# A change to a kernel

A Trainium2 kernel in raw Bass. Each change is traced through the code before it is run; then its result is given, and at the end why.

## The inputs

From the reference program:

~~~python
D_MODEL = 1024
BATCH = 1
SEQ = 1024
DEPTH = 2
N_EVEN = (DEPTH + 1) // 2
N_ODD = DEPTH // 2
DN_ALPHA = (2.0 * DEPTH) ** 0.25
DN_BETA = (8.0 * DEPTH) ** -0.25
RNN_WIDTH = D_MODEL // 2
RNN_HEADS = 8
RNN_HEAD_DIM = RNN_WIDTH // RNN_HEADS
CONV_WIDTH = 4
RG_C = 8.0
MLA_HEADS = 8
MLA_NOPE = 64
MLA_ROPE = 32
MLA_V = 64
MLA_Q_RANK = D_MODEL // 4
MLA_KV_RANK = D_MODEL // 8
MLA_WIDTH = MLA_HEADS * MLA_V
ROPE_THETA = 10000.0
Q_BLOCK = 128
AB_WIDTH = RNN_WIDTH + MLA_WIDTH
AB_IN = RNN_WIDTH + AB_WIDTH + MLA_Q_RANK + MLA_KV_RANK + MLA_ROPE
SSD_INNER = 2 * D_MODEL
SSD_HEAD_DIM = 64
SSD_HEADS = SSD_INNER // SSD_HEAD_DIM
SSD_GROUPS = 4
SSD_STATE = 128
SSD_CHUNK = 128
SSD_CONV_DIM = SSD_INNER + 2 * SSD_GROUPS * SSD_STATE
SSD_IN = SSD_INNER + SSD_CONV_DIM + SSD_HEADS
DEPTH_2 = 1
MIX_WIDTH = D_MODEL
ATTN_WIDTH = MIX_WIDTH // 2
SSM_WIDTH = MIX_WIDTH - ATTN_WIDTH
HEAD_DIM = 64
N_HEADS = ATTN_WIDTH // HEAD_DIM
BLOCK = 128
SSM_GROUP = 16
D_FF = 2816
def setup_inputs(seed=0):
    out = dict(first_inputs(seed))
    for name, value in second_inputs(seed + 1).items():
        if name != "x":
            out[name + "_2"] = value
    return out
def setup_inputs(seed=0):
    import zlib
    import numpy as np
    out = dict(_drawn_inputs(seed))
    spreads = {}
    factors = {'ab_conv_b': 2.693,
     'ab_gate_a_b': 8.0,
     'ab_gate_x_b': 8.0,
     'mla_q_norm': 8.0,
     'mla_kv_norm': 8.0,
     'ssd_conv_b': 4.148,
     'a_re_2': 200.0,
     'b_glu_2': 23.167,
     'ffn2_post_g_2': 3.542,
     'a_im_2': 33.296,
     'log_dt_2': 37.944,
     'b_re_2': 45.32,
     'b_im_2': 46.936,
     'c_re_2': 45.472,
     'c_im_2': 46.256}
    for name, (base, spread) in spreads.items():
        noise = np.random.default_rng([zlib.crc32(name.encode()), seed]).standard_normal(out[name].shape)
        drawn = base * np.exp(spread * noise) if base else spread * noise
        out[name] = __import__('jax').numpy.asarray(drawn.astype(out[name].dtype))
    for name, factor in factors.items():
        out[name] = (out[name] * factor).astype(out[name].dtype)
    return out
~~~

## The kernel

This version passes the check below. Parts that the changes do not touch are left out, as marked.

~~~python
import math
from contextlib import ExitStack
import numpy as np
import concourse.bass as bass
from concourse import mybir
F32 = mybir.dt.float32
F32R = mybir.dt.float32r
I32 = mybir.dt.int32
ALU = mybir.AluOpType
ACT = mybir.ActivationFunctionType
P = 128
SEQ = 1024
D = 1024
KT = D // P
TT = SEQ // P
HALF = 512
RNN = 512
MLA_HEADS, NOPE, ROPE = 8, 64, 32
Q_RANK, KV_RANK = 256, 128
AB_IN = RNN + 1024 + Q_RANK + KV_RANK + ROPE
MLA_SCALE = (NOPE + ROPE) ** -0.5
DN_ALPHA = 4.0 ** 0.25
SSD_INNER, SSD_HEADS, SSD_GROUPS, SSD_P = 2048, 32, 4, 64
HPG = SSD_HEADS // SSD_GROUPS
GW = SSD_INNER // SSD_GROUPS
# ... lines 26 to 29 left out
ATT_HEADS, HD = 8, 64
NEG = -1.0e30
# ... lines 32 to 63 left out
    at = 0
# ... lines 65 to 72 left out
class Steps:
    def __init__(self, eng, sem):
        self.eng, self.sem, self.n, self.i, self.per = eng, sem, 0, None, 0
# ... lines 76 to 79 left out
    def wait(self, mark=None):
        k = self.n if mark is None else mark
        self.eng.wait_ge(self.sem, k if self.i is None else k + self.i * self.per)
    def link(self, ins):
        self(ins)
        self.wait()
    def enter(self, i, per):
        self.i, self.per, self.start = i, per, self.n
    def leave(self, turns):
        assert self.n - self.start == self.per, (self.n - self.start, self.per)
        self.n, self.i = self.start + turns * self.per, None
# ... lines 91 to 94 left out
def _build(nc, ctx, ins, out):
    sems = {}
    def sem(name):
        if name not in sems:
            sems[name] = ctx.enter_context(nc.semaphore(name))
        return sems[name]
    base = 16512
    def at(name, kib, shape, dt=F32):
        return nc.alloc_sbuf_tensor_at(name, shape, dt, offset=base + int(kib * 1024))
# ... lines 104 to 106 left out
    IDENT = at("IDENT", 24, [P, P])
    ONES = at("ONES", 24.5, [P, P])
    GT = at("GT", 25, [P, P])
    LE = at("LE", 25.5, [P, P])
# ... lines 111 to 117 stand in the diff
    ACC = at("ACC", 32, [P, KT, SEQ])
    XH = at("XH", 64, [P, KT, SEQ], F32R)
    XL = at("XL", 96, [P, KT, SEQ], F32R)
    HH = at("HH", 128, [P, KT, SEQ], F32R)
    HL = at("HL", 160, [P, KT, SEQ], F32R)
    T = [at(f"T{k}", 192 + 4 * k, [P, SEQ]) for k in range(3)]
# ... lines 124 to 127 left out
    G = at("G", 128, [P, KT, SEQ])
    Y = at("Y", 160, [P, KT, SEQ])
    RG = [at(f"RG{k}", 64 + 16 * k, [P, 4, SEQ]) for k in range(4)]
    BD = at("BD", 112, [P, 2, 4, P])
    NB = [at(f"NB{k}", 116 + 4 * k, [P, SEQ]) for k in range(3)]
    POSI = at("POSI", 200, [P, SEQ], I32)
    QT = at("QT", 64, [P, 2, SEQ])
# ... lines 135 to 147 stand in the diff
    SYT = at("SYT", 128, [P, TT, GW])
    BT = at("BT", 144, [P, SEQ])
    CT = at("CT", 148, [P, SEQ])
    BTOK = at("BTOK", 152, [P, TT, P])
# ... lines 152 to 154 left out
    XTOK = at("XTOK", 176, [P, TT, GW])
# ... lines 156 to 161 left out
    MQ = at("MQ", 128, [P, 4, SEQ])
    MK = at("MK", 144, [P, 4, SEQ])
    MV = at("MV", 160, [P, TT, 512])
# ... lines 165 to 171 stand in the diff
    GIN = at("GIN", 96, [P, S5_Q, 2, P])
    RMT = at("RMT", 192, [P, S5_Q, S5_N])
# ... lines 174 to 198 left out
    SQP = at("SQP", 156, [P, 2, HALF])
    RP = at("RP", 188, [P, 2, HALF])
    SQQ = [at("SQQ0", 204, [P, HALF]), at("SQQ1", 29.75, [P, HALF])]
    RPRE = T[2]
    PS = [ctx.enter_context(nc.psum_tensor(f"PS{k}", [P, 1024], F32)) for k in range(2)]
    PA = ctx.enter_context(nc.psum_tensor("PA", [P, 1024], F32))
    PB = ctx.enter_context(nc.psum_tensor("PB", [P, 1024], F32))
    XRES = nc.dram_tensor("x_residual", [KT, P, SEQ], F32, kind="Internal").ap()
    CS_D = nc.dram_tensor("ssd_decay_sums", [TT * SSD_HEADS, P], F32, kind="Internal").ap()
# ... lines 208 to 218 left out
    def load_block(sp, b, src, cols=1024, i=None, per=0, kt=KT, view=None):
# ... lines 220 to 222 left out
        for dst, part in (view(WS[:, s]) if view else [(WS[:, s, 0:cols].rearrange("p (k c) -> p k c", k=kt), src)]):
# ... lines 224 to 246 left out
    def half(h):
        return slice(0, SEQ) if h is None else slice(h * HALF, (h + 1) * HALF)
# ... lines 249 to 267 left out
    NORM = {}
# ... lines 269 to 272 left out
    def norm_squares(act, name, x, wait=None, i=None, bufs=T):
        turn, sq0, kts = NORM[name]
# ... lines 275 to 281 left out
    def norm_rstd(act, steps, name, n, eps, i=None, bufs=T):
        turn, sq0, kts = NORM[name]
# ... lines 284 to 286 left out
    def norm_rows(pe, name, i=None, bufs=T):
        turn, sq0, kts = NORM[name]
# ... lines 289 to 298 left out
    def const_pool(pool, st):
# ... lines 300 to 308 left out
        sel = nc.gpsimd.affine_select
        st(sel(out=IDENT[:], in_=IDENT[:], compare_op=ALU.not_equal, fill=1.0, base=0, pattern=[[-1, P]], channel_multiplier=1))
        st(sel(out=CMASK[:], in_=CMASK[:], compare_op=ALU.is_ge, fill=NEG, base=0, pattern=[[-1, P]], channel_multiplier=1))
        st(sel(out=GT[:], in_=ONES[:], compare_op=ALU.is_gt, fill=0.0, base=0, pattern=[[-1, P]], channel_multiplier=1))
        st(sel(out=LE[:], in_=ONES[:], compare_op=ALU.is_ge, fill=0.0, base=0, pattern=[[1, P]], channel_multiplier=-1))
# ... lines 314 to 321 left out
    def vec_loads():
        rows = lambda a: a.rearrange("(k p) -> p k", p=P)
        yield vec("conv_w", 0, 16).rearrange("p (t k) -> p t k", k=4), ins["ab_conv_w"][0].rearrange("k (t p) -> p t k", p=P)
        for name, src in (("conv_b", "ab_conv_b"), ("ga_b", "ab_gate_a_b"), ("gx_b", "ab_gate_x_b"), ("lam", "ab_lambda"),
                          ("qn", "mla_q_norm"), ("kvn", "mla_kv_norm"), ("ln1_g", "ab_ln_g"), ("ln1_b", "ab_ln_b"),
                          ("ln2_g", "ssd_ln_g"), ("ln2_b", "ssd_ln_b"), ("f1_pre", "ffn1_pre_g_2"),
                          ("f1_post", "ffn1_post_g_2"), ("m_pre", "mix_pre_g_2"), ("m_post", "mix_post_g_2"),
                          ("f2_pre", "ffn2_pre_g_2"), ("f2_post", "ffn2_post_g_2"), ("dsk", "d_skip_2"), ("bglu", "b_glu_2")):
# ... lines 330 to 336 left out
        for name, src in (("dtb", "ssd_dt_bias"), ("alog", "ssd_a_log"), ("ssd_d", "ssd_d")):
# ... lines 338 to 343 left out
        for dst, src in vec_loads():
# ... lines 345 to 350 left out
    PAB = (PA, PB)
# ... lines 352 to 411 left out
    def kr_view(ws):
        w = ws.rearrange("p (k c) -> p k c", k=KT)
        c0 = AB_IN - ROPE
        for r in range(4):
            for half in range(2):
                src = c0 + 16 * (half if r % 2 == 0 else 1 - half)
# ... lines 418 to 423 left out
        load_block(sp, KR_BLOCK, None, view=kr_view)
# ... lines 425 to 459 left out
    def conv(st, dst, b, taps, bias, last_sem):
        v, src = nc.vector, PS[b % 2]
        st.link(v.tensor_scalar(dst, src[:], taps(3), bias, ALU.mult, ALU.add))
        for d in range(1, 4):
            i_ = v.scalar_tensor_tensor(dst[:, d:], src[:, :SEQ - d], taps(3 - d), dst[:, d:], ALU.mult, ALU.add)
# ... lines 465 to 516 left out
    def rg_tensor(pe):
# ... lines 518 to 520 left out
        for t in range(4):
            if t:
                pe.wait_ge(RGS, 2 * t)
            for k in range(2):
                for h in range(2):
                    last = nc.tensor.matmul(PAB[k][:, h * HALF:(h + 1) * HALF], BD[:, k, t], Y[:, t, h * HALF:(h + 1) * HALF],
                                            start=True, stop=True)
                last.then_inc(RGP, 1)
    def rg_scalar(act, st):
        for t in range(4):
            for k, (dst, b) in enumerate(((RGR, "ga_b"), (RGI, "gx_b"))):
                act.wait_ge(RGP, 2 * t + k + 1)
                nc.scalar.activation(dst[:, t], PAB[k][:], ACT.Sigmoid, bias=vec(b, t)).then_inc(RGS, 1)
        act.wait_ge(RGS, 8)
        for t in range(4):
            c = SM[:, 264 + t:265 + t]
            nc.scalar.activation(RGAA[:, t], RGR[:, t], ACT.Exp, scale=c).then_inc(RGA, 1)
            act.wait_ge(RGA, 2 * t + 1)
            nc.scalar.activation(RGR[:, t], RGR[:, t], ACT.Tanh, scale=c).then_inc(RGA, 1)
        q_norm_scalar(act, st)
        for t in range(4):
            act.wait_ge(RGW, t + 1)
            nc.scalar.activation(RGR[:, t], RGR[:, t], ACT.Sqrt, scale=-1.0).then_inc(RGM, 1)
        kv_norm_scalar(act, st)
    def rg_vector(dve, st):
        v = nc.vector
        for t in range(4):
# ... lines 548 to 550 left out
            st.link(v.tensor_tensor(RGI[:, t], RGI[:, t], Y[:, t], ALU.mult))
        q_norm_vector(dve, st)
        for t in range(4):
            dve.wait_ge(RGM, t + 1)
            st.link(v.tensor_tensor(RGI[:, t], RGI[:, t], RGR[:, t], ALU.mult))
# ... lines 556 to 662 stand in the diff
    def q_norm_scalar(act, st):
        norm_squares(act, "q", lambda k: Y[:, 4 + k], bufs=LB)
        norm_rstd(act, st, "q", Q_RANK, EPS6, bufs=LB)
    def kv_norm_scalar(act, st):
        act.wait_ge(QN, 2)
        norm_squares(act, "kv", lambda k: Y[:, 6], bufs=LB)
        norm_rstd(act, st, "kv", KV_RANK, EPS6, bufs=LB)
    def q_norm_vector(dve, st):
# ... lines 671 to 674 left out
        for k in range(2):
            nc.vector.scalar_tensor_tensor(Y[:, 4 + k], Y[:, 4 + k], vec("qn", k), NB[2][:], ALU.mult, ALU.mult).then_inc(QN, 1)
# ... lines 677 to 688 stand in the diff
                head_weights(sp, i, s)
    def head_weights(sp, i, s):
        c = (NOPE + ROPE) * 2 * i + (NOPE + ROPE) * s
        sp.dma_start(WUQ[:, s, :, 0:96], w_uq[:, :, bass.ds(c, 96)]).then_inc(WQL[s], 16)
        sp.dma_start(WUQ[:, s, :, 96:112], w_uq[:, :, bass.ds(c + 80, 16)]).then_inc(WQL[s], 16)
        sp.dma_start(WUQ[:, s, :, 112:128], w_uq[:, :, bass.ds(c + 64, 16)]).then_inc(WQL[s], 16)
        sp.dma_start(WK[:, s], w_ukv[:, bass.ds(2 * P * i + P * s, NOPE)]).then_inc(WQL[s], 16)
    def mla_tensor(pe):
        pe.wait_ge(WKVL, 16)
        pe.wait_ge(RGU, 4)
        pe.wait_ge(QN, 3)
        for t in range(TT):
            if t >= 2:
                pe.wait_ge(VCOP, t - 1)
            nc.tensor.matmul(PAB[t % 2][:, 0:HALF].rearrange("p (h c) -> p h c", h=MLA_HEADS), Y[:, 6, t * P:(t + 1) * P],
# ... lines 704 to 710 stand in the diff
                    c = slice(h * HALF, (h + 1) * HALF)
                    for kt in range(2):
                        nc.tensor.matmul(q[:, c], WUQ[:, s, kt], Y[:, 4 + kt, c], start=(kt == 0), stop=(kt == 1))
# ... lines 714 to 732 stand in the diff
            st(v.tensor_copy(KTT[RR, s], Y[RR, 7]))
# ... lines 734 to 742 stand in the diff
                dve.wait_ge(QKC, 2 * i + s + 1)
# ... lines 744 to 762 stand in the diff
    def gate1_lo(dve, k):
        dve.wait_ge(XHI, TT + k + 1)
        nc.vector.tensor_tensor(HL[:, k], T[k % 2][:], HH[:, k].bitcast(F32), ALU.subtract).then_inc(X_OK, 1)
    def gate1_scalar(act):
        for k in range(KT):
            act.wait_ge(GHI, k + 1)
            nc.scalar.activation(HH[:, k], T[k % 2][:], ACT.Copy).then_inc(XHI, 1)
# ... lines 770 to 776 left out
    def acc_vector(dve, st, b0, n=KT):
        for m in range(n):
            b = b0 + m
            dve.wait_ge(BLOCK_DONE[b % 2], times(b))
            nc.vector.tensor_tensor(ACC[:, m], ACC[:, m], PS[b % 2][:], ALU.add).then_inc(PS_READ[b % 2], 1)
# ... lines 782 to 787 left out
    def ln_vector(dve, st, turn, name, g, b_last, split):
# ... lines 789 to 792 left out
        for k in range(2, KT):
            i_ = v.tensor_tensor(T[2][:], T[2][:], ACC[:, k], ALU.add)
# ... lines 795 to 904 left out
    SMASK = sem("ssd_masked")
# ... lines 906 to 915 left out
    def ssd_load(sp, g, kind, j):
        b = SSD_AT[g, kind, j]
        if kind == "out":
            src = w_ssd_out[g * GW:(g + 1) * GW, j * P:(j + 1) * P].rearrange("(k p) c -> p k c", p=P)
# ... lines 920 to 928 left out
    def ssd_load_sums(sp, g, c):
# ... lines 930 to 938 left out
        src = CS_D[r:r + HPG, :].rearrange("h l -> (h l)").unsqueeze(0).broadcast_to([P, HPG * P])
# ... lines 940 to 999 left out
        src = conv_dst(f)
# ... lines 1001 to 1090 left out
        dst = XTOK[:, :, f * P:(f + 1) * P] if f < 4 else BTOK[:]
# ... lines 1092 to 1167 left out
        nc.gpsimd.affine_select(out=d, in_=d, compare_op=ALU.is_ge, fill=NEG, base=0, pattern=[[0, HPG], [1, P]],
                                channel_multiplier=-1).then_inc(SMASK, 1)
# ... lines 1170 to 1213 left out
        dst = RP[:, h] if m == 0 else SQP[:, m % 2]
# ... lines 1215 to 1247 left out
        dst = RPRE[:, c] if k == 0 else SQQ[k % 2][:]
# ... lines 1249 to 1267 left out
        nc.scalar.activation(r, r, ACT.Exp, scale=-0.5).then_inc(Q_RSTD, 1)
# ... lines 1269 to 1376 left out
        for dst, src in parts:
            pool.dma_start(dst, src.rearrange("k p t -> p k t")).then_inc(RESID, 16)
    GATE_SILU, HID_RAW, HIDH, HIDL = (sem(n) for n in ("gate_silu", "hidden_raw", "hidden_hi", "hidden_lo"))
    HID_TURN = FT + FFN_HEAD
    def ffn_sync(sp, b0, w_in, w_out):
        wi = w_in.rearrange("(k p) c -> p k c", p=P)
        b, f0 = b0, 0
# ... lines 1384 to 1388 left out
        for n, nf in enumerate(FFN_PARTS):
# ... lines 1390 to 1394 left out
            if n < 2:
                with sp.Fori(0, KT // 2) as i:
                    for j in range(2):
                        src = w_out[f0 * P:(f0 + nf) * P, bass.ds((i * 2 + j) * P, P)].rearrange("(k p) c -> p k c", p=P)
                        load_block(sp, b + j, src, cols=nf * P, kt=nf, i=i, per=2)
                b += KT
            else:
                for m in range(2 * KT):
                    src = w_out[f0 * P:(f0 + nf) * P, (m % KT) * P:(m % KT + 1) * P].rearrange("(k p) c -> p k c", p=P)
# ... lines 1404 to 1406 left out
    def ffn_tensor(pe, turn, b0):
        u = 2 * turn
        b, f0 = b0, 0
# ... lines 1410 to 1438 left out
    def ffn_scalar(act, st, turn, b0):
        u, b, f0 = 2 * turn, b0, 0
        n0 = HID_TURN * turn
# ... lines 1442 to 1477 left out
    def ffn_vector(dve, turn, b0):
        v = nc.vector
        u, b, f0 = 2 * turn, b0, 0
        n0 = HID_TURN * turn
# ... lines 1482 to 1508 left out
    MVT, MVC = sem("mix_v_turned"), sem("mix_v_copied")
# ... lines 1510 to 1562 left out
    def mix_dst(j):
        return MQ[:, j] if j < 4 else (MK[:, j - 4] if j < 8 else T[j % 2])
    def mix_vector(dve, st):
        tt = nc.vector.tensor_tensor
        for h in range(2):
            dve.wait_ge(Q_RSTD, 2 + h + 1)
            for j in range(MIX_HEAD):
                b, c = mix_block(j, h), half(h)
                dve.wait_ge(BLOCK_DONE[b % 2], times(b))
                tt(mix_dst(j)[:, c], PS[b % 2][:, c], RPRE[:, c], ALU.mult).then_inc(PS_READ[b % 2], 1)
# ... lines 1573 to 1575 left out
        for j in range(16):
            b = mix_block(j)
            if j >= MIX_HEAD:
# ... lines 1579 to 1581 left out
                if j < 12:
                    i_ = tt(mix_dst(j)[:], PS[b % 2][:], RPRE[:], ALU.mult)
                else:
                    i_ = tt(MU[:, j - 12].rearrange("p (j n) -> p n j", j=S5_T), by_place(PS[b % 2][:]), by_place(RPRE[:]), ALU.mult)
                i_.then_inc(PS_READ[b % 2], 1)
                split_lo(dve, b + 2, cols=cols_of(b + 2))
            if 2 <= j < 9:
                s5_powers(dve, st, j - 2)
            if j == 12:
# ... lines 1591 to 1602 stand in the diff
    def multiplicity(dve, st):
        v = nc.vector
        dve.wait_ge(IOTA, 1)
        dve.wait_ge(MVC, 4)
        st.link(v.tensor_scalar(LOGI[:], DISTI[:], 3, None, ALU.bitwise_and))
        st.link(v.tensor_scalar(PA[:], LOGI[:], 0.0, None, ALU.is_equal))
        st.link(v.scalar_tensor_tensor(PA[:], DISTI[:], 512.0, PA[:], ALU.is_le, ALU.mult))
        st.link(v.tensor_scalar(LOGI[:], DISTI[:], 15, None, ALU.bitwise_and))
        st.link(v.tensor_copy(DIST[:], DISTI[:]))
        st.link(v.scalar_tensor_tensor(PB[:], LOGI[:], 0.0, PA[:], ALU.is_equal, ALU.add))
        st.link(v.scalar_tensor_tensor(PA[:], DIST[:], 128.0, PB[:], ALU.is_le, ALU.add))
# ... lines 1614 to 1654 stand in the diff
        "kernel", "kernel_copied", "toeplitz_zero", "toeplitz", "u_stored", "u_loaded", "inputs", "inputs_read", "states", "y",
        "y_copied", "y_stored", "y_skip", "gelu", "z_hi", "z_lo", "glu", "mixed_hi", "mixed_lo"))
    S5YL = [sem(f"s5_y_loaded{h}") for h in range(2)]
    U_D = nc.dram_tensor("s5_u", [512, SEQ], F32, kind="Internal").ap()
    Y_D = nc.dram_tensor("s5_y", [512, SEQ], F32, kind="Internal").ap()
    def slot(k):
        return SM[:, 32 + 16 * k:48 + 16 * k]
# ... lines 1662 to 1664 left out
    def s5_bank(k):
        return (PA, PB, PS[0], PS[1])[k][:].rearrange("p (q m) -> p q m", q=8)
    def s5_parameter_loads(eng):
        eng.wait_ge(SPILLED, 64)
        eng.wait_ge(XLO_OK, 4 * KT)
        ld = lambda d, s: eng.dma_start(d, s, allow_slow_non_contiguous=True).then_inc(S5L, 16)
# ... lines 1671 to 1678 left out
    def s5_inputs_pool(pool, st):
        tt = nc.gpsimd.tensor_tensor
        pool.wait_ge(SMALL_V, S5PW)
        shape = [P, S5_Q, S5_T, S5_CH]
        a = [RPW[:, k].rearrange("p j q -> p q j").unsqueeze(3).broadcast_to(shape) for k in range(2)]
        b = [BB[:, k].unsqueeze(2).broadcast_to(shape) for k in range(2)]
# ... lines 1685 to 1687 left out
            st.link(tt(GTMP[:], y[0], y[1], ALU.mult))
            st.link(tt(out, out, GTMP[:], op))
# ... lines 1690 to 1696 stand in the diff
            eng.dma_start(UG[16 * j:16 * j + 16], u[j]).then_inc(UGL, 16)
        eng.wait_ge(S5GT, 4)
        nc.gpsimd.memset(TOE[:], 0.0).then_inc(S5Z, 1)
        eng.wait_ge(S5Z, 1)
        eng.wait_ge(S5KC, 4)
        for j in range(S5_T):
            eng.dma_start(TOE[16 * j:16 * j + 16, :, 16 * j:], K0S[0:16, :, 0:P - 16 * j]).then_inc(S5TOE, 16)
        y = Y_D.rearrange("(g c) (j n) -> j c g n", c=S5_CH, j=S5_T)
        for h in range(2):
            g = slice(16 * h, 16 * h + 16)
            eng.wait_ge(S5YC, 2 * h + 2)
            for j in range(S5_T):
                eng.dma_start(y[j][:, g], UG[16 * j:16 * j + 16, g]).then_inc(YD, 16)
            eng.wait_ge(YD, 16 * S5_T * (h + 1))
            eng.dma_start(S5Y[:, 2 * h:2 * h + 2], Y_D.rearrange("(i p) t -> p i t", p=P)[:, 2 * h:2 * h + 2]).then_inc(S5YL[h], 16)
# ... lines 1712 to 1719 left out
    def s5_powers(dve, st, part):
# ... lines 1721 to 1723 left out
        if part == 0:
# ... lines 1725 to 1764 left out
    def s5_vector(dve, st):
# ... lines 1766 to 1769 left out
        shape = [P, S5_Q, S5_T + 1, S5_CH]
# ... lines 1771 to 1779 left out
        for _ in range(3):
# ... lines 1781 to 1794 left out
        for h, (pr, pi) in enumerate(((PA, PB), (PS[0], PS[1]))):
# ... lines 1796 to 1806 left out
            part = lambda t, c: t[:, 8 * h:8 * h + 8, c]
# ... lines 1808 to 1828 left out
    def s5_scalar(act, st):
        act.wait_ge(S5CT, 1)
        for r in range(2):
            src = PA[0:64].rearrange("p (k q r c) -> p k q r c", k=2, q=S5_Q, r=2)[:, :, :, r]
            nc.scalar.activation(CC[64 * r:64 * r + 64], src, ACT.Copy).then_inc(S5CC, 1)
        for k in range(4):
            act.wait_ge(S5GT, k + 1)
            nc.scalar.activation(GIN[:, 4 * k:4 * k + 4].rearrange("p q r m -> p (q r m)"), PAB[k % 2][:], ACT.Copy).then_inc(S5GIN, 1)
        for k in range(4):
            act.wait_ge(S5K, k + 1)
            nc.scalar.activation(s5_half(K0S, k)[0:16], s5_bank(k)[0:16], ACT.Copy).then_inc(S5KC, 1)
        for k in range(4):
            act.wait_ge(S5Yp, k + 1)
            nc.scalar.activation(s5_half(UG, k), s5_bank(k), ACT.Copy).then_inc(S5YC, 1)
        for k in range(4):
            act.wait_ge(S5YU, k + 1)
            nc.scalar.activation(by_place(ACC[:, 4 + k]), S5Y[:, k].rearrange("p (j n) -> p n j", j=S5_T), ACT.Gelu_apprx_tanh).then_inc(S5G, 1)
            act.wait_ge(S5G, k + 1)
            nc.scalar.activation(ZH[:, k], ACC[:, 4 + k], ACT.Copy).then_inc(S5ZH, 1)
        for m in range(4):
# ... lines 1849 to 1852 left out
            nc.scalar.activation(T[m % 2][:], PS[b % 2][:], ACT.Sigmoid, bias=vec("bglu", m)).then_inc(PS_READ[b % 2], 1)
            split_hi(act, b + 2, cols=cols_of(b + 2))
        for k in range(KT):
            if k >= 4:
                act.wait_ge(S5GLU, k - 3)
            nc.scalar.activation(XH[:, k], ACC[:, k], ACT.Copy).then_inc(MIXH, 1)
# ... lines 1859 to 1865 stand in the diff
        last.then_inc(S5CT, 1)
        pe.wait_ge(S5CC, 2)
        pe.wait_ge(S5GP, 1)
        for k in range(4):
            if k >= 2:
                pe.wait_ge(S5GIN, k - 1)
            for t in range(8):
                q, ri = 4 * k + t // 2, t % 2
                last = nc.tensor.transpose(PAB[k % 2][:, t * P:(t + 1) * P], GP[:, ri, q], IDENT[:])
# ... lines 1875 to 1877 left out
        for h, pair in enumerate(((PA, PB), (PS[0], PS[1]))):
            for r in range(2):
                rows = slice(64 * r, 64 * r + 64)
                for t in range(8):
                    for ri in range(2):
                        last = nc.tensor.matmul(pair[r][0:16, t * P:(t + 1) * P], BB[rows, ri, 8 * h + t],
                                                CA[rows, ri, 8 * h + t, 0:S5_T].rearrange("p k c -> p (k c)"),
# ... lines 1885 to 1888 left out
        for h, pair in enumerate(((PA, PB), (PS[0], PS[1]))):
            for t in range(8):
                q = 8 * h + t
                for r in range(2):
                    rows = slice(64 * r, 64 * r + 64)
# ... lines 1894 to 1897 left out
        for h, pair in enumerate(((PA, PB), (PS[0], PS[1]))):
            pe.wait_ge(S5V, h + 1)
            for r in range(2):
                rows = slice(64 * r, 64 * r + 64)
# ... lines 1902 to 1959 left out
    def _(sp):
# ... lines 1961 to 1971 left out
    def _(pool):
        st = Steps(pool, sem("pool_steps"))
# ... lines 1974 to 1980 stand in the diff
        tail_pool(pool, 1)
        head_pool(pool, 1)
# ... lines 1983 to 1993 left out
    def _(pe):
# ... lines 1995 to 2013 left out
    def _(act):
        st = Steps(act, sem("act_steps"))
# ... lines 2016 to 2034 left out
    def _(dve):
        st = Steps(dve, sem("dve_steps"))
# ... lines 2037 to 2067 left out
~~~

## The check

Each version is built for the chip and then run in the instruction-level simulator with its race detector on. The run must end, and the outputs must be finite and agree with the reference within bounds. A version can fail by a data race, a semaphore race, a deadlock, NaN or inf, wrong values, a read of memory that it has not written, or a refusal by the build. The simulator fills memory that was never written with NaN and refuses most reads of bytes that still belong to an earlier tile. The race detector takes semaphore waits and drains, with what follows from them, as order. Queue order serves between TensorE's matmuls and transposes, except in the row-tile case below; on another engine it does not order a compute instruction's write after an earlier compute instruction's read, whatever the distance. It also counts as data races, when nothing orders them, two engines on one PSUM bank and 32-partition quadrant, reads included; two matmuls from different row tiles of one tiling mode into one bank and quadrant; and two Pool instructions in which different Q7 cores both read or both write the same 16 partitions, the cores being counted from each operand's start partition. A wait on an engine's compute instruction covers its earlier compute instructions. Most reads of SBUF or PSUM bytes last written under another tensor's name are refused, padding included.

## Change 1, to the kernel above

~~~diff
--- before.py
+++ after.py
@@ -111,7 +111,6 @@
     CMASK = at("CMASK", 26, [P, P])
     VT = at("VT", 26.5, [P, VEC_COLS])
     SM = at("SM", 28.25, [P, 320])
-    GV = at("GV", 29.5, [P, 34])
     EP = at("EP", 29.65625, [P, 24])
     EDX = at("EDX", 29.75, [P, TT, SSD_HEADS])
     CDEC = at("CDEC", 30.75, [P, TT, SSD_HEADS])
@@ -135,13 +134,17 @@
     KTT = at("KTT", 72, [P, 2, SEQ])
     VTOK = at("VTOK", 80, [P, TT, 512])
     PP = at("PP", 96, [P, 2, SEQ])
-    PT = at("PT", 104, [P, 2, SEQ])
-    YTOK = at("YTOK", 112, [P, TT, 512])
+    PT = [at(f"PT{k}", 104 + 8 * k, [P, 2, SEQ]) for k in range(2)]
+    SEL = at("SEL", 124, [16, TT, P])
+    ROWS = at("ROWS", 206.5, [16, P])
+    SUMS = at("SUMS", 29.5, [P, 32])
+    YFIRST = at("YFIRST", 29.75, [P, HALF])
     WUQ = at("WUQ", 204, [P, 2, 2, P])
     WUKV = at("WUKV", 200, [P, 1024])
     WK = at("WK", 206, [P, 2, NOPE])
     COS = at("COS", 192, [P, SEQ])
     SIN = at("SIN", 196, [P, SEQ])
+    BIAS = at("BIAS", 200, [P, SEQ])
     YGH = at("YGH", 176, [P, 4, SEQ], F32R)
     YGL = at("YGL", 144, [P, 4, SEQ], F32R)
     XST = at("XST", 128, [P, 4, SEQ])
@@ -165,7 +168,7 @@
     MU = at("MU", 176, [P, 4, SEQ])
     DIST = at("DIST", 192, [P, SEQ])
     LOGC = at("LOGC", 196, [P, SEQ])
-    BIAS = at("BIAS", 200, [P, SEQ])
+    DBIAS = at("DBIAS", 64, [P, 4, SEQ])
     UG = at("UG", 64, [P, S5_GROUPS, P])
     GP = at("GP", 80, [P, 2, S5_Q, P])
     TOE = at("TOE", 80, [P, S5_GROUPS, P])
@@ -556,107 +559,181 @@
             v.tensor_tensor_scan(Y[:, t], RGAA[:, t], RGI[:, t], 0.0, ALU.mult, ALU.add).then_inc(RGU, 1)
         kv_norm_vector(dve, st)
     class Attention:
-        def __init__(self, name, keys, scale, turn):
-            self.keys, self.scale, self.n0, self.f0 = keys, scale, 64 * turn, 4 * turn
-            self.scored, self.neg_max, self.probs = (sem(f"{name}_{what}") for what in ("scored", "neg_max", "probs"))
-            self.probs_turned, self.probs_t = (sem(f"{name}_{what}") for what in ("probs_turned", "probs_t"))
-            self.weighted, self.out_read = (sem(f"{name}_{what}") for what in ("weighted", "out_read"))
-            self.out_turned, self.out_copied = (sem(f"{name}_{what}") for what in ("out_turned", "out_copied"))
-        def queries(self, s):
-            return QT[0:self.keys, s] if self.keys != HD else QT[HD * s:HD * s + HD, 0]
-        def key_tile(self, s):
-            return KTT[0:self.keys, s] if self.keys != HD else KTT[HD * s:HD * s + HD, 0]
-        def tensor(self, pe, i, values):
-            n = 16 * i + self.n0
-            for j in range(18):
-                if j < 17:
-                    for q in ([0, 1] if j == 0 else [j + 1]):
-                        if q > 15:
-                            continue
-                        s, qb = divmod(q, TT)
-                        if q >= 2:
-                            pe.wait_ge(self.probs, n + q - 1)
-                        for c in range(0, qb + 1, 4):
-                            m = min(4, qb + 1 - c)
-                            last = nc.tensor.matmul(PS[q % 2][:, c * P:(c + m) * P], self.queries(s)[:, qb * P:(qb + 1) * P],
-                                                    self.key_tile(s)[:, c * P:(c + m) * P], start=True, stop=True)
-                        last.then_inc(self.scored, 1)
-                if j < 16:
-                    pe.wait_ge(self.probs, n + j + 1)
-                    if j:
-                        pe.wait_ge(self.probs_t, n + j)
-                    for kb in range(j % TT + 1):
-                        last = nc.tensor.transpose(PA[:, kb * P:(kb + 1) * P], PP[:, j % 2, kb * P:(kb + 1) * P], IDENT[:])
-                    last.then_inc(self.probs_turned, 1)
-                if 1 <= j < 17:
-                    q = j - 1
-                    pe.wait_ge(self.probs_t, n + q + 1)
-                    if q >= 2:
-                        pe.wait_ge(self.out_read, n + q - 1)
-                    for kb in range(q % TT + 1):
-                        last = nc.tensor.matmul(PB[:, (q % 2) * HALF:(q % 2) * HALF + 2 * HD], PT[:, q % 2, kb * P:(kb + 1) * P],
-                                                values(kb, i), start=(kb == 0), stop=(kb == q % TT))
-                    last.then_inc(self.weighted, 1)
-        def scalar(self, act, i):
-            n = 16 * i + self.n0
-            for j in range(17):
-                if j < 16:
-                    qb = j % TT
-                    act.wait_ge(self.neg_max, n + j + 1)
-                    if j >= 2:
-                        act.wait_ge(self.probs_turned, n + j - 1)
-                    if j >= 4:
-                        act.wait_ge(self.out_read, n + j - 3)
-                    nc.scalar.activation(PP[:, j % 2, 0:(qb + 1) * P], PS[j % 2][:, 0:(qb + 1) * P], ACT.Exp,
-                                         bias=SM[:, 8 + j % 4:9 + j % 4], scale=self.scale,
-                                         accum_out=SM[:, 16 + j % 4:17 + j % 4]).then_inc(self.probs, 1)
-                if j:
-                    q = j - 1
-                    act.wait_ge(self.probs_turned, n + q + 1)
-                    if q >= 2:
-                        act.wait_ge(self.weighted, n + q - 1)
-                    w = (q % TT + 1) * P
-                    nc.scalar.activation(PT[:, q % 2, 0:w], PA[:, 0:w], ACT.Copy).then_inc(self.probs_t, 1)
-        def vector(self, dve, st, i, head):
-            n = 16 * i + self.n0
-            v = nc.vector
-            for j in range(18):
-                if j < 16:
-                    s, qb = divmod(j, TT)
-                    if qb == 0:
-                        head(s)
-                    if j >= 4:
-                        dve.wait_ge(self.probs, n + j - 3)
-                    dve.wait_ge(self.scored, n + j + 1)
-                    st(v.memset(SM[:, 31:32], 0.0))
-                    w = (qb + 1) * P
-                    st.link(v.tensor_tensor_reduce(PS[j % 2][:, 0:w], PS[j % 2][:, 0:w], BIAS[:, SEQ - w:], 1.0, NEG, ALU.add,
-                                                   ALU.max, SM[:, j % 4:j % 4 + 1]))
-                    v.tensor_scalar(SM[:, 8 + j % 4:9 + j % 4], SM[:, j % 4:j % 4 + 1], -self.scale, None,
-                                    ALU.mult).then_inc(self.neg_max, 1)
-                if j >= 2:
-                    q = j - 2
-                    s, qb = divmod(q, TT)
-                    dve.wait_ge(self.weighted, n + q + 1)
-                    st.link(v.reciprocal(SM[:, 24 + q % 4:25 + q % 4], SM[:, 16 + q % 4:17 + q % 4]))
-                    v.tensor_scalar(YTOK[:, qb, bass.ds(2 * HD * i + HD * s, HD)], PB[:, (q % 2) * HALF + HD * s:(q % 2) * HALF + HD * s + HD],
-                                    SM[:, 24 + q % 4:25 + q % 4], None, ALU.mult).then_inc(self.out_read, 1)
-        def turn_tensor(self, pe):
-            pe.wait_ge(self.out_read, self.n0 + 64)
-            for f in range(4):
-                if f >= 2:
-                    pe.wait_ge(self.out_copied, self.f0 + f - 1)
-                for t in range(TT):
-                    last = nc.tensor.transpose(PAB[f % 2][:, t * P:(t + 1) * P], YTOK[:, t, f * P:(f + 1) * P], IDENT[:])
-                last.then_inc(self.out_turned, 1)
-        def turn_vector(self, dve, dst):
-            for f in range(4):
-                dve.wait_ge(self.out_turned, self.f0 + f + 1)
-                nc.vector.tensor_copy(dst(f), PAB[f % 2][:]).then_inc(self.out_copied, 1)
+        def __init__(self, turn, queries, keys, values, bias, first, dst):
+            self.u0, self.g0 = 32 * turn, 4 * turn
+            self.queries, self.keys, self.values, self.bias, self.first, self.dst = queries, keys, values, bias, first, dst
+        def chunks(self, u):
+            p, qb = divmod(u, TT)
+            return 12 * p + (qb if qb < 4 else 2 * qb - 4)
+        def score_cols(self, qb):
+            a = HALF if qb in (1, 3) else 0
+            return slice(a, a + (qb + 1) * P)
+        def scores(self, pe, v):
+            u, (p, qb) = self.u0 + v, divmod(v, TT)
+            need = 2 * u if qb == 0 or qb >= 4 else 2 * u - 2
+            if need > 0:
+                pe.wait_ge(PROBS, need)
+            a = self.score_cols(qb).start
+            for c in range(0, qb + 1, 4):
+                m = min(4, qb + 1 - c)
+                for s in range(2):
+                    last = nc.tensor.matmul(PS[s][:, a + c * P:a + (c + m) * P], self.queries(p, s)[:, qb * P:(qb + 1) * P],
+                                            self.keys(p, s)[:, c * P:(c + m) * P], start=True, stop=True)
+            last.then_inc(SCORED, 1)
+        def turn(self, pe, v, s, c):
+            u, qb = self.u0 + v, v % TT
+            if c == 0:
+                pe.wait_ge(PROBS, 2 * u + s + 1)
+            if self.chunks(u) + c:
+                pe.wait_ge(TCOPIED[s], self.chunks(u) + c)
+            for kb in range(4 * c, min(4 * c + 4, qb + 1)):
+                last = nc.tensor.transpose(PA[:, s * HALF + (kb - 4 * c) * P:s * HALF + (kb - 4 * c + 1) * P],
+                                           PP[:, s, kb * P:(kb + 1) * P], IDENT[:])
+            last.then_inc(TURNED[s], 1)
+        def weigh(self, pe, v):
+            u, (p, qb) = self.u0 + v, divmod(v, TT)
+            for s in range(2):
+                pe.wait_ge(TCOPIED[s], self.chunks(u + 1))
+            if qb % 4 == 0 and u:
+                pe.wait_ge(OUT_READ, u // 4)
+            for kb in range(qb + 1):
+                for s in range(2):
+                    last = nc.tensor.matmul(PB[HD * s:HD * s + HD, HALF + (qb % 4) * P:HALF + (qb % 4 + 1) * P], self.values(p, s, kb),
+                                            PT[u % 2][:, s, kb * P:(kb + 1) * P], start=(kb == 0), stop=(kb == qb))
+            last.then_inc(WEIGHTED, 1)
+        def norm_turn(self, pe, p):
+            g = self.g0 + p
+            pe.wait_ge(NORM_R, g + 1)
+            if g:
+                pe.wait_ge(NORM_Y, 2 * g)
+            nc.tensor.transpose(PB[0:16, 0:P], SUMS[:, 16 * (g % 2):16 * (g % 2) + 16], IDENT[:]).then_inc(NORM_T, 1)
+        def norm_spread(self, pe, p, h):
+            g = self.g0 + p
+            if h == 0:
+                pe.wait_ge(NORM_C, g + 1)
+            else:
+                pe.wait_ge(NORM_Y, 2 * g + 1)
+            for t in range(4):
+                last = nc.tensor.matmul(PB[:, t * P:(t + 1) * P], SEL[:, 4 * h + t], ROWS[:], start=True, stop=True)
+            last.then_inc(NORM_B, 1)
+        def tensor(self, pe, v0, v1):
+            for v in range(v0, v1 + 2):
+                if v < v1:
+                    self.scores(pe, v)
+                t = v - 1 if v0 < v <= v1 else None
+                if t is not None:
+                    self.turn(pe, t, 0, 0)
+                    self.turn(pe, t, 1, 0)
+                    if t % TT >= 4:
+                        self.turn(pe, t, 0, 1)
+                if v >= v0 + 2:
+                    self.weigh(pe, v - 2)
+                if t is not None and t % TT >= 4:
+                    self.turn(pe, t, 1, 1)
+                p, k = v // TT - 1, v % TT
+                if p >= 0 and v < v1 and k in (2, 3, 4):
+                    self.norm_tensor(pe, p, k - 2)
+        def norm_tensor(self, pe, p, part):
+            if part == 0:
+                self.norm_turn(pe, p)
+            else:
+                self.norm_spread(pe, p, part - 1)
+        def copy_out(self, eng, v, s, c):
+            u, qb = self.u0 + v, v % TT
+            eng.wait_ge(TURNED[s], self.chunks(u) + c + 1)
+            if u >= 2:
+                eng.wait_ge(WEIGHTED, u - 1)
+            w = (min(4 * c + 4, qb + 1) - 4 * c) * P
+            dst, src = PT[u % 2][:, s, c * HALF:c * HALF + w], PA[:, s * HALF:s * HALF + w]
+            i_ = nc.scalar.activation(dst, src, ACT.Copy) if s == 0 else nc.vector.tensor_copy(dst, src)
+            i_.then_inc(TCOPIED[s], 1)
+        def scalar(self, act, v0, v1):
+            for v in range(v0, v1 + 1):
+                if v > v0:
+                    for c in range(1 if (v - 1) % TT < 4 else 2):
+                        self.copy_out(act, v - 1, 0, c)
+                if v == v1:
+                    break
+                u, (p, qb) = self.u0 + v, divmod(v, TT)
+                w, col = self.score_cols(qb), 16 * (p % 2) + 2 * qb
+                if qb == 0 and self.g0 + p >= 2:
+                    act.wait_ge(NORM_T, self.g0 + p - 1)
+                for s in range(2):
+                    act.wait_ge(NEG_MAX, 2 * u + s + 1)
+                    if self.chunks(u):
+                        act.wait_ge(TURNED[s], self.chunks(u))
+                    k = 8 + 2 * (u % 2) + s
+                    nc.scalar.activation(PP[:, s, 0:(qb + 1) * P], PS[s][:, w], ACT.Exp, bias=SM[:, k:k + 1], scale=self.scale,
+                                         accum_out=SUMS[:, col + s:col + s + 1]).then_inc(PROBS, 1)
+        def vector(self, dve, st, v0, v1):
+            tv = nc.vector
+            for v in range(v0, v1 + 2):
+                if v < v1:
+                    u, (p, qb) = self.u0 + v, divmod(v, TT)
+                    w = self.score_cols(qb)
+                    dve.wait_ge(SCORED, u + 1)
+                    for s in range(2):
+                        if u >= 2:
+                            dve.wait_ge(PROBS, 2 * u - 3 + s)
+                        k = 2 * (u % 2) + s
+                        st(tv.memset(SM[:, 31:32], 0.0))
+                        st.link(tv.tensor_tensor_reduce(PS[s][:, w], PS[s][:, w], self.bias(p, s)[:, SEQ - (qb + 1) * P:], 1.0, NEG,
+                                                        ALU.add, ALU.max, SM[:, k:k + 1]))
+                        tv.tensor_scalar(SM[:, 8 + k:9 + k], SM[:, k:k + 1], -self.scale, None, ALU.mult).then_inc(NEG_MAX, 1)
+                if v0 < v <= v1:
+                    for c in range(1 if (v - 1) % TT < 4 else 2):
+                        self.copy_out(dve, v - 1, 1, c)
+                if v >= v0 + 2 and (v - 2) % 4 == 3:
+                    self.read_out(dve, v - 2)
+                p, k = v // TT - 1, v % TT
+                if p >= 0 and v < v1 and k in (2, 3, 4):
+                    self.norm_vector(dve, p, k - 2)
+                self.between(dve, st, v)
+        def between(self, dve, st, v):
+            pass
+        def read_out(self, dve, v):
+            u, p, h = self.u0 + v, v // TT, (v % TT) // 4
+            dve.wait_ge(WEIGHTED, u + 1)
+            d = self.first(p) if h == 0 else self.dst(p, 1)
+            src = PB[:, HALF:]
+            if len(d.shape) == 3:
+                src = src.rearrange("p (t c) -> p t c", t=4)
+            nc.vector.tensor_copy(d, src).then_inc(OUT_READ, 1)
+            if h == 1:
+                g = self.g0 + p
+                dve.wait_ge(PROBS, 2 * u + 2)
+                r = SUMS[:, 16 * (g % 2):16 * (g % 2) + 16]
+                nc.vector.reciprocal(r, r).then_inc(NORM_R, 1)
+        def norm_vector(self, dve, p, part):
+            g = self.g0 + p
+            if part == 0:
+                dve.wait_ge(NORM_T, g + 1)
+                nc.vector.tensor_copy(ROWS[:], PB[0:16, 0:P]).then_inc(NORM_C, 1)
+                return
+            h = part - 1
+            dve.wait_ge(NORM_B, 2 * g + part)
+            dve.wait_ge(OUT_READ, 2 * g + part)
+            src, d, r = self.first(p) if h == 0 else self.dst(p, 1), self.dst(p, h), PB[:, 0:HALF]
+            if len(d.shape) == 3:
+                r = r.rearrange("p (t c) -> p t c", t=4)
+                src = src if len(src.shape) == 3 else src.rearrange("p (t c) -> p t c", t=4)
+            nc.vector.tensor_tensor(d, src, r, ALU.mult).then_inc(NORM_Y, 1)
+    SCORED, NEG_MAX, PROBS, WEIGHTED, OUT_READ = (sem("attention_" + n) for n in ("scored", "neg_max", "probs", "weighted", "out_read"))
+    TURNED, TCOPIED = ([sem(f"attention_{n}{s}") for s in range(2)] for n in ("turned", "copied"))
+    NORM_R, NORM_T, NORM_C, NORM_B, NORM_Y = (sem("attention_norm_" + n) for n in ("inverse", "turned", "rows", "spread", "applied"))
+    SELECT = sem("selector_ready")
+    def select_pool(pool, st):
+        st.link(nc.gpsimd.memset(SEL[:], 0.0))
+        sel = SEL[:].rearrange("p t (s c) -> p t s c", s=2)
+        nc.gpsimd.affine_select(out=sel, in_=sel, compare_op=ALU.not_equal, fill=1.0, base=0, pattern=[[-2, TT], [-1, 2], [0, HD]],
+                                channel_multiplier=1).then_inc(SELECT, 1)
     QN = sem("latents_normed")
     WQL = [sem(f"head_weights{s}") for s in range(2)]
     WKVL, VPROD, VCOP, QKP, QKC, QKR = (sem(n) for n in ("w_ukv_loaded", "v_products", "v_copied", "qk_products", "qk_copied", "qk_rotated"))
-    mla = Attention("attention", NOPE + ROPE, MLA_SCALE, 0)
+    ycols = lambda p, h: VTOK[:, 4 * h:4 * h + 4, p * P:(p + 1) * P]
+    mla = Attention(0, lambda p, s: QT[0:NOPE + ROPE, s], lambda p, s: KTT[0:NOPE + ROPE, s],
+                    lambda p, s, kb: VTOK[:, kb, p * P + HD * s:p * P + HD * s + HD], lambda p, s: BIAS, lambda p: YFIRST[:], ycols)
+    mla.scale = MLA_SCALE
     w_uq = ins["mla_w_uq"][0].rearrange("(k p) c -> p k c", p=P)
     w_ukv = ins["mla_w_ukv"][0]
     LB = (NB[1], NB[2])
@@ -677,12 +754,14 @@
     def kv_norm_vector(dve, st):
         dve.wait_ge(RSTD, 2)
         nc.vector.scalar_tensor_tensor(Y[:, 6], Y[:, 6], vec("kvn"), NB[2][:], ALU.mult, ALU.mult).then_inc(QN, 1)
-    def mla_loads(sp):
+    def mla_loads(sp, st):
         sp.wait_ge(PS_READ[1], 8)
         sp.dma_start(WUKV[:], w_ukv).then_inc(WKVL, 16)
         sp.wait_ge(SMALL_A, TRIG)
         for s in range(2):
             head_weights(sp, 0, s)
+        sp.wait_ge(QN, 3)
+        select_pool(sp, st)
         with sp.Fori(1, MLA_HEADS // 2) as i:
             sp.wait_ge(QKP, 2 * i)
             for s in range(2):
@@ -704,7 +783,10 @@
                              WUKV[:].rearrange("p (h c) -> p h c", h=MLA_HEADS)[:, :, NOPE:], start=True,
                              stop=True).then_inc(VPROD, 1)
         pe.wait_ge(VCOP, TT)
-        with pe.Fori(0, MLA_HEADS // 2) as i:
+        for i in range(MLA_HEADS // 2):
+            if i:
+                pe.wait_ge(OUT_READ, 2 * i)
+                pe.wait_ge(NORM_Y, 2 * i - 2)
             for s, (q, k) in enumerate(((PA, PB), (PS[0], PS[1]))):
                 pe.wait_ge(WQL[s], 64 * i + 64)
                 for h in range(2):
@@ -714,19 +796,21 @@
                     last = nc.tensor.matmul(k[0:NOPE, c], WK[:, s], Y[:, 6, c], start=True, stop=True)
                 last.then_inc(QKP, 1)
             pe.wait_ge(QKR, 2 * i + 2)
-            mla.tensor(pe, i, lambda kb, i: VTOK[:, kb, bass.ds(2 * HD * i, 2 * HD)])
-            pe.wait_ge(mla.out_read, 16 * i + 16)
-        mla.turn_tensor(pe)
+            if i == 0:
+                pe.wait_ge(SELECT, 1)
+            mla.tensor(pe, TT * i, TT * i + TT)
+        for part in range(3):
+            mla.norm_tensor(pe, 3, part)
     def mla_scalar(act):
         for t in range(TT):
             act.wait_ge(VPROD, t + 1)
             nc.scalar.activation(VTOK[:, t], PAB[t % 2][:, 0:HALF], ACT.Copy).then_inc(VCOP, 1)
-        with act.Fori(0, MLA_HEADS // 2) as i:
+        for i in range(MLA_HEADS // 2):
             for s, (q, k) in enumerate(((PA, PB), (PS[0], PS[1]))):
                 act.wait_ge(QKP, 2 * i + s + 1)
                 nc.scalar.activation(QT[0:NOPE, s], q[0:NOPE], ACT.Copy)
                 nc.scalar.activation(PP[RR, s], q[RS_], ACT.Copy).then_inc(QKC, 1)
-            mla.scalar(act, i)
+            mla.scalar(act, TT * i, TT * i + TT)
     def mla_vector(dve, st):
         v = nc.vector
         for s in range(2):
@@ -734,9 +818,7 @@
         dve.wait_ge(VPROD, TT)
         st(v.memset(BIAS[:, 0:SEQ - P], 0.0))
         st.link(v.tensor_copy(BIAS[:, SEQ - P:], CMASK[:]))
-        PER = 2 * 3 + 16 * 3
-        with dve.Fori(0, MLA_HEADS // 2) as i:
-            st.enter(i, PER)
+        for i in range(MLA_HEADS // 2):
             for s, (q, k) in enumerate(((PA, PB), (PS[0], PS[1]))):
                 dve.wait_ge(QKP, 2 * i + s + 1)
                 st(v.tensor_copy(KTT[0:NOPE, s], k[0:NOPE]))
@@ -744,19 +826,23 @@
                 st(v.tensor_tensor(QT[RR, s], q[RR], COS[RR], ALU.mult))
                 st.link(v.tensor_tensor(PP[RR, s], PP[RR, s], SIN[RR], ALU.mult))
                 v.tensor_tensor(QT[RR, s], QT[RR, s], PP[RR, s], ALU.add).then_inc(QKR, 1)
-            mla.vector(dve, st, i, lambda s: None)
-            st.leave(MLA_HEADS // 2)
-        mla.turn_vector(dve, lambda f: Y[:, 4 + f])
+            mla.vector(dve, st, TT * i, TT * i + TT)
+        for part in range(3):
+            mla.norm_vector(dve, 3, part)
     GHI = sem("gated")
     def gate1_vector(dve, st):
         for k in range(KT):
-            if k >= 4:
-                dve.wait_ge(mla.out_copied, k - 3)
+            if k == 4:
+                dve.wait_ge(NORM_Y, 8)
             elif k == 0:
                 dve.wait_ge(RGU, 4)
             if k >= 2:
                 dve.wait_ge(X_OK, TT + k - 1)
-            nc.vector.tensor_tensor(T[k % 2][:], Y[:, k], G[:, k], ALU.mult).then_inc(GHI, 1)
+            if k < 4:
+                nc.vector.tensor_tensor(T[k % 2][:], Y[:, k], G[:, k], ALU.mult).then_inc(GHI, 1)
+            else:
+                by_tile = lambda t: t.rearrange("p (t c) -> p t c", t=TT)
+                nc.vector.tensor_tensor(by_tile(T[k % 2][:]), VTOK[:, :, (k - 4) * P:(k - 3) * P], by_tile(G[:, k]), ALU.mult).then_inc(GHI, 1)
             if k:
                 gate1_lo(dve, k - 1)
         gate1_lo(dve, KT - 1)
@@ -1591,12 +1677,15 @@
                 multiplicity(dve, st)
         dve.wait_ge(SMALL_A, MULT_LN)
         st.link(nc.vector.scalar_tensor_tensor(LOGC[:], PB[:], -NEG, LOGC[:], ALU.mult, ALU.add))
-        st(nc.vector.tensor_scalar(LOGC[:], LOGC[:], 1.0 / DIL_SCALE, None, ALU.mult))
+        st.link(nc.vector.tensor_scalar(LOGC[:], LOGC[:], 1.0 / DIL_SCALE, None, ALU.mult))
     DISTI = at("DISTI", 192, [P, SEQ], I32)
     LOGI = at("LOGI", 196, [P, SEQ], I32)
-    IOTA, PAIR = sem("distances"), sem("pair_ready")
+    IOTA = sem("distances")
     DIL_SCALE = HD ** -0.5
-    dil = Attention("attention", HD, DIL_SCALE, 1)
+    dil = Attention(1, lambda p, s: MQ[HD * s:HD * s + HD, p], lambda p, s: MK[HD * s:HD * s + HD, p],
+                    lambda p, s, kb: MV[:, kb, p * P + HD * s:p * P + HD * s + HD],
+                    lambda p, s: DBIAS[:, (2 * p + s) % 4], lambda p: ACC[:, p, half(0)], lambda p, h: ACC[:, p, half(h)])
+    dil.scale = DIL_SCALE
     def dist_pool(pool):
         pool.wait_ge(MVT, 4)
         nc.gpsimd.iota(DISTI[:], pattern=[[-1, SEQ]], base=SEQ - P, channel_multiplier=1).then_inc(IOTA, 1)
@@ -1614,41 +1703,38 @@
         st.link(v.scalar_tensor_tensor(PB[:], DIST[:], 0.0, PA[:], ALU.is_ge, ALU.mult))
         st.link(v.tensor_scalar(PA[:], PB[:], 1.0, None, ALU.max))
         v.tensor_scalar(PB[:], PB[:], 1.0, -1.0, ALU.min, ALU.add).then_inc(SMALL_V, 1)
-    def pair_pool(pool, i, static):
-        for dst, src in ((QT, MQ), (KTT, MK)):
-            nc.gpsimd.tensor_copy(dst[:, 0], src[:, i] if static else src[:, bass.ds(i, 1)].rearrange("p a t -> p (a t)")).then_inc(PAIR, 1)
     def dil_pool(pool, st):
         for b in (mix_block(14), mix_block(15)):
             pool.wait_ge(PS_READ[b % 2], times(b))
-        pair_pool(pool, 0, True)
+        select_pool(pool, st)
         s5_inputs_pool(pool, st)
-        with pool.Fori(1, ATT_HEADS // 2) as i:
-            pool.wait_ge(dil.scored, 16 * i + 64)
-            pool.wait_ge(PAIR, 2)
-            pair_pool(pool, i, False)
     def dil_tensor(pe):
         for b in (mix_block(14), mix_block(15)):
             pe.wait_ge(PS_READ[b % 2], times(b))
-        with pe.Fori(0, ATT_HEADS // 2) as i:
-            pe.wait_ge(PAIR, 2 * i + 2)
-            dil.tensor(pe, i, lambda kb, i: MV[:, kb, bass.ds(2 * HD * i, 2 * HD)])
-        dil.turn_tensor(pe)
+        pe.wait_ge(MVC, 4)
+        pe.wait_ge(SELECT, 2)
+        dil.tensor(pe, 0, 32)
+        for part in range(3):
+            dil.norm_tensor(pe, 3, part)
     def dil_scalar(act):
-        with act.Fori(0, ATT_HEADS // 2) as i:
-            dil.scalar(act, i)
+        dil.scalar(act, 0, 32)
+    def dil_bias(st, p, s):
+        st.link(nc.vector.scalar_tensor_tensor(DBIAS[:, (2 * p + s) % 4], DIST[:], -(0.5 ** (2 * p + s + 1)) / DIL_SCALE, LOGC[:],
+                                               ALU.mult, ALU.add))
+    def dil_between(dve, st, v):
+        p, k = divmod(v, TT)
+        if p < 3 and k in (1, 2):
+            dil_bias(st, p + 1, k - 1)
+        if v == 4:
+            dve.wait_ge(S5GP, 1)
+    dil.between = dil_between
     def dil_vector(dve, st):
-        v = nc.vector
-        st(v.memset(EP[:, 2:3], -0.5 / DIL_SCALE))
-        st.wait()
-        with dve.Fori(0, ATT_HEADS // 2) as i:
-            st.enter(i, 2 * 2 + 16 * 3)
-            def head(s):
-                st.link(v.scalar_tensor_tensor(BIAS[:], DIST[:], EP[:, 2:3], LOGC[:], ALU.mult, ALU.add))
-                st.link(v.tensor_scalar(EP[:, 2:3], EP[:, 2:3], 0.5, None, ALU.mult))
-            dil.vector(dve, st, i, head)
-            st.leave(ATT_HEADS // 2)
+        for s in range(2):
+            dil_bias(st, 0, s)
         dve.wait_ge(SPILLED, 64)
-        dil.turn_vector(dve, lambda f: ACC[:, f])
+        dil.vector(dve, st, 0, 32)
+        for part in range(3):
+            dil.norm_vector(dve, 3, part)
     (S5L, S5CT, S5CC, S5GP, S5GT, S5GIN, S5CA, S5K, S5KC, S5Z, S5TOE, UD, UGL, S5S, S5ROT, S5V, S5Yp, S5YC,
      YD, S5YU, S5G, S5ZH, S5ZL, S5GLU, MIXH, MIXL) = (sem("s5_" + n) for n in (
         "parameters", "c_turned", "c_ready", "g_ready", "g_turned", "g_copied", "ca_ready",
@@ -1690,7 +1776,8 @@
         nc.gpsimd.tensor_copy(EP[:, 4:5], EP[:, 0:1]).then_inc(S5GP, 1)
     def s5_loads(eng):
         eng.dma_start(U_D.rearrange("(i p) t -> p i t", p=P), MU[:]).then_inc(UD, 16)
-        eng.wait_ge(dil.out_read, 128)
+        eng.wait_ge(WEIGHTED, 64)
+        eng.wait_ge(OUT_READ, 16)
         eng.wait_ge(UD, 16)
         u = U_D.rearrange("(g c) (j n) -> j c g n", c=S5_CH, j=S5_T)
         for j in range(S5_T):
@@ -1859,7 +1946,7 @@
         tail_scalar(act, st, 2)
     def s5_tensor(pe):
         pe.wait_ge(S5L, 16 * 8)
-        pe.wait_ge(dil.out_copied, 8)
+        pe.wait_ge(NORM_Y, 16)
         for k in range(2):
             for t in range(4):
                 last = nc.tensor.transpose(PA[0:64, (4 * k + t) * P:(4 * k + t + 1) * P], CN[:, k, t], IDENT[:])
@@ -1974,7 +2061,7 @@
         const_pool(pool, st)
         rg_pool(pool)
         rg_loads(pool)
-        mla_loads(pool)
+        mla_loads(pool, st)
         ssd_pool(pool)
         ln2_pool(pool)
         reload_pool(pool, 1, B_MIX - 2 * KT - 1)
~~~

### Trace

1. Hunks in order.
 - Layout: GV removed; PT becomes two 8 KiB tensors at 104 and 112; SEL at 124, ROWS at 206.5, SUMS at 29.5 and YFIRST at 29.75 are new; YTOK is gone; DBIAS at 64.
 - `Attention` rewritten: 32 units per turn, and V^T·P^T goes straight to feature-major output in PB bank 1.
 - Row sums are inverted, transposed, spread through SEL in PB bank 0 and applied later. New SCORED..NORM_Y and SELECT semaphores.
 - mla: Pool builds SEL, and the tensor, scalar and vector loops become static.
 - gate1 reads VTOK for k >= 4.
 - dil: reads MQ/MK directly, four bias slots, writes ACC early.
 - s5_loads and s5_tensor get new waits.

2. Space. SUMS takes 128 B, 29.5 to 29.625, below EP at 29.656. YFIRST takes 2 KiB, 29.75 to 31.75, over EDX and CDEC, which belong to SSD. WK ends at 206.5 and ROWS at 207, so the top is 16512 + 211968 = 228480 B, under 229376. PT1 spans 112-120 and SEL 124-128, both inside the old YTOK range 112-128 that attention owned in both turns. DBIAS spans 64-80, the old QT and KTT range; GP starts at 80. Other uses of GV lie in unseen lines, if any exist.

3. Is SEL written over live NB[2]? Pool waits `QN, 3`, and the third increment is kv_norm's last read of NB[2]. In the second turn the bytes were XL[:,7]; Pool waits PS_READ for the last two mix blocks, after the products. The pattern gives r - 2t - s, so row 2qb+s selects half s. This matches `col = 16*(p%2)+2*qb` plus s. Memset and select are linked.

4. Score banks. qb 0 and 2 use bank 0 of PS[s], qb 1 and 3 use bank 1, qb >= 4 both. For qb=1, need is 2u-2, covering unit u-2, while u-1 sits in the other bank. For qb=4 and qb=0, need is 2u, so every exp is finished. DVE's reduce for u+1 and ACT's exp for u therefore stay in different banks. In dil the K=64 row tiles 0 and 64 write PS[0] and PS[1], separate banks; no row-tile clash.

5. Chunk counts. chunks: 0,1,2,3,4,6,8,10, then 12. turn(u=5,s,c=1) waits TCOPIED[s] >= 7, chunk 0 of unit 5. PA bank s is read by ACT for s=0 and DVE for s=1. exp(u) waits TURNED[s] >= chunks(u), so PP has been turned. The copy into PT[u%2] waits WEIGHTED u-1, which covers unit u-2.

6. weigh. s=0 writes partitions 0-63 and s=1 64-127 of PB bank 1. Two accumulation groups are open in one bank; the Trainium skill on PSUM says `first_mm` clears per bank and written quadrants, so different quadrants are independent. The four qb column groups run one after another, so a later start clears only bits of finished groups. The qb=0 and qb=4 units wait OUT_READ u//4; at u=32 that is 8, equal to the first turn's eight read_outs.

7. Deadlock by hand. PE trip 0: scores(0). DVE sets NEG_MAX 1 and 2, ACT PROBS 1 and 2. Trip 1: scores(1) needs nothing, then turn(0). Trip 5: scores(5) needs PROBS 10; exp(4) needs unit 3 turned, done in trip 4. turn(4,1,1) comes after weigh(3), which needs DVE's copy of unit 3 from DVE trip 4. DVE trip 5 then gives NEG_MAX(5), copies unit 4 and reads out unit 3 on WEIGHTED 4. Nothing circular. Trip 10: norm_turn waits NORM_R 1, from DVE trip 9 or from the mla tail at v1+1. Trip 11 waits NORM_C, from DVE trip 10. Trip 12 waits NORM_Y 1, from DVE trip 11. Last trips 32 and 33 only turn and weigh; then come three norm parts on both engines.

8. Norm buffers. SUMS half g%2 is rewritten by ACT after NORM_T g-1, the transpose of g-2; its reciprocal precedes that by NORM_R. All 16 columns are written before reading. ROWS is rewritten after NORM_T g+1, behind PE's earlier reads. The next norm_turn waits NORM_Y 2g before touching PB bank 0. DVE reads of bank 0 and PE writes of bank 1 never share a bank.

9. YFIRST: does DVE's write at trip 5 of a pair race its read at trip 3? DVE waits WEIGHTED for unit 3, signalled in PE trip 5. PE trip 4 had waited `NORM_Y, 2 * g + 1`, the signal of that read, so a semaphore chain exists. Reading it back waits OUT_READ 2g+1.

10. VTOK reuse. read_out h=1 writes VTOK tiles 4-7 in pair p's columns after WEIGHTED of its last unit, when all V reads for p are done. h=0 writes tiles 0-3 later. Other pairs use other columns. Shapes are [P,4,128] on both sides. gate1 k=4 waits NORM_Y 8, all four pairs. Partition is feature, so `VTOK[:, :, (k-4)*P...]` is the right [feature, tile, token] view.

11. mla pair boundary. Projection i writes PA, PB and PS. PE waits OUT_READ 2i and NORM_Y 2i-2; the pending norm of pair i-1 holds only SUMS, YFIRST and VTOK. PA copies are covered by weigh's TCOPIED waits, PS by turn's PROBS waits. ACT's write of QT and PP follows QKP, behind the old scores and transposes. The static step counter no longer needs PER. Pool's weight loop still waits QKP 2i.

12. dil biases. Slopes are -(0.5^(head+1))/scale, the same as halving from -0.5. Pair p+1's slots are filled at trips 1 and 2 of pair p, over the slots of p-1, whose reduces were linked. The LOGC scaling is now linked before reading. The first fill over XH follows BLOCK_DONE for the last mix products. MQ, MK and MV are covered by PS_READ of both parities and MVC 4; SELECT waits 2.

13. ACC written early: could S5 operands or the spill be live in ACC[:,0:4]? SPILLED 64 is waited before the loop. `if v == 4: dve.wait_ge(S5GP, 1)` stands before the first read_out at trip 5, so Pool's inputs are finished. Pool's path to S5GP waits on mix work and S5PW, nothing in attention. The placement of the remaining S5 tensors is in left-out lines; the old code also filled ACC[:,0:4] before s5_tensor.

14. Tail. UG's load over DBIAS waits WEIGHTED 64 and OUT_READ 16, after all reduces. s5_tensor waits NORM_Y 16, so PA and PB are free and ACC is complete. The removed pair copies took only the PAIR and scored waits with them, and their QT/KTT targets are no longer used in dil.

15. Operands. Every DVE op has at most one PSUM input; Pool touches only SBUF; the spread matmul has K=16 at partition 0 on both operands.

16. Weighing: no fault follows from the printed lines. The riskiest access is the early ACC write, closed by SPILLED 64 and S5GP 1 as far as the printed lines reach; next is YFIRST, closed by NORM_Y 2g+1 through WEIGHTED. The forecast is a pass.

Verdict before the run: it passes the check (chance of passing: 83 in 100).

### Result

The version passed the check. It also gave the right result on a Trainium2 chip.

## Why change 1 passed

A near version failed with a data race:

~~~text
RaceCondition: Single-core race (core 0)
READ(LOGC_127) without proper synchronization with prior op WRITE(LOGC_127) which is DVE instruction #1417, but this READ is only synchronized with DVE instructions through #1416.
Prior Instruction I-18864 : DVE TensorScalarPtr wait:S[dve_steps]>=499 out=[dt.float32@LOGC_127_set:[[1024, 128], [1, 1024]]] in=[dt.float32@LOGC_127_set:[[1024, 128], [1, 1024]], 8] op0=AluOpType.mult reverse0=False op1=AluOpType.bypass reverse1=False apply_transpose=False is_tensor_scalar_addr=False is_scalar_tensor_tensor=False is_tensor_tensor_scan=False negate_second_output=False  update:S[dve_steps]++1
[cut]
~~~

From that version to this one:

~~~diff
--- before.py
+++ after.py
@@ -1678,5 +1678,5 @@
         dve.wait_ge(SMALL_A, MULT_LN)
         st.link(nc.vector.scalar_tensor_tensor(LOGC[:], PB[:], -NEG, LOGC[:], ALU.mult, ALU.add))
-        st(nc.vector.tensor_scalar(LOGC[:], LOGC[:], 1.0 / DIL_SCALE, None, ALU.mult))
+        st.link(nc.vector.tensor_scalar(LOGC[:], LOGC[:], 1.0 / DIL_SCALE, None, ALU.mult))
     DISTI = at("DISTI", 192, [P, SEQ], I32)
     LOGI = at("LOGI", 196, [P, SEQ], I32)
~~~

`dil_bias` reads `LOGC` at the head of `dil_vector`. The last write of `LOGC` is the DVE scaling by `1.0 / DIL_SCALE` at the end of `mix_vector`. Before the change, that scaling was issued through `st(...)` without a wait, and the old `dil_vector` opened with a memset of `EP[:, 2:3]` and `st.wait()`. This wait also covered the scaling. The change removes the memset and its wait, and the first `dil_bias` now comes before any printed wait. The order must therefore come from the scaling itself: `st.link(nc.vector.tensor_scalar(LOGC[:], LOGC[:], ...))` increments `dve_steps` and waits for it.

The near version differs only in having `st(` there. Its message names the writer, DVE #1417, a multiply in place on `LOGC_127` that waits for `dve_steps` 499. The unordered READ of `LOGC_127` is synchronized only through #1416. The message does not print the reader; it is likely the first `dil_bias`.

The deciding rule is in the check: semaphore waits and drains give order. The Trainium skill's VectorE page agrees for the chip: the DRAIN after each op does not make a same-engine read-after-write safe, and a measured copy of a tile's tail read stale columns. The near version was not run on a chip as far as is shown.

The trace in hindsight. The forecast was right. Step 12 decided it: "The LOGC scaling is now linked before reading". Step 14 listed the waits lost with the pair copies, but no step listed the `st.wait()` lost with the `EP` memset, which is why the link is needed; step 16 ranked the ACC write and YFIRST as riskiest instead.

Step 4 is false in "DVE's reduce for u+1 and ACT's exp for u therefore stay in different banks". For units with qb 4 and 5 both use both banks of `PS[s]`; there `PROBS` at 2u orders them before the scores.

Steps 2 and 13 rested on left-out lines: other uses of `GV`, and S5 tensors in `ACC[:, 0:4]`. The pass settles both for the simulator, and the right chip result is one run.

To carry over. When a change removes an instruction together with its `st.wait()`, list the earlier DVE writes that this wait also covered, and check that each later DVE read of them still has a semaphore wait in front.
